# A change to a kernel

A Trainium2 kernel in Tile. Each change is traced through the code before it is run; then its result is given, and at the end why.

## The inputs

From the reference program:

~~~python
D_MODEL = 1024
BATCH = 1
SEQ = 256
DEPTH = 2
ATT_HEADS = 8
ATT_HEAD_DIM = 64
ATT_WIDTH = ATT_HEADS * ATT_HEAD_DIM
MOBA_BLOCK = 256
MOBA_TOPK = 3
MOBA_Q_CHUNK = 32
RET_HEADS = 4
RET_HEAD_DIM = 128
RET_WIDTH = RET_HEADS * RET_HEAD_DIM
RET_CHUNK = 128
ROPE_BASE = 10000.0
IN_PROJ_WIDTH = 3 * ATT_WIDTH + 4 * RET_WIDTH
D_FF = 2816
N_EXPERTS = 8
TOP_K = 2
EXPERT_D_FF = 2816
MOE_GROUP = 128
EPS = 1e-6
kernel_name = "hymba_moba_retnet_moe_adaln"
_drawn_inputs = setup_inputs
def setup_inputs(seed: int = 0) -> dict:
    key = jax.random.key(seed)
    ks = jax.random.split(key, 20)
    n_dense = (DEPTH + 1) // 2
    n_moe = DEPTH // 2
    D = D_MODEL
    def nrm(k, shape, scale):
        return jax.random.normal(k, shape, jnp.float32) * scale
    return {
        "x": nrm(ks[0], (BATCH, SEQ, D), 1.0),
        "c": nrm(ks[1], (BATCH, D), 1.0),
        "norm_mix_g": 1.0 + nrm(ks[2], (DEPTH, D), 0.05),
        "norm_ffn_g": 1.0 + nrm(ks[3], (DEPTH, D), 0.05),
        "ada_w": nrm(ks[4], (DEPTH, D, 6 * D), 0.5 * D ** -0.5),
        "ada_b": nrm(ks[5], (DEPTH, 6 * D), 0.02),
        "w_in": nrm(ks[6], (DEPTH, D, IN_PROJ_WIDTH), D ** -0.5),
        "w_out": nrm(ks[7], (DEPTH, ATT_WIDTH + RET_WIDTH, D), (ATT_WIDTH + RET_WIDTH) ** -0.5),
        "att_out_g": 1.0 + nrm(ks[8], (DEPTH, ATT_WIDTH), 0.05),
        "ret_out_g": 1.0 + nrm(ks[9], (DEPTH, RET_WIDTH), 0.05),
        "ffn_w_gate": nrm(ks[10], (n_dense, D, D_FF), D ** -0.5),
        "ffn_w_up": nrm(ks[11], (n_dense, D, D_FF), D ** -0.5),
        "ffn_w_down": nrm(ks[12], (n_dense, D_FF, D), D_FF ** -0.5),
        "router_w": nrm(ks[13], (n_moe, D, N_EXPERTS), D ** -0.5),
        "moe_w_gate": nrm(ks[14], (n_moe, N_EXPERTS, D, EXPERT_D_FF), D ** -0.5),
        "moe_w_up": nrm(ks[15], (n_moe, N_EXPERTS, D, EXPERT_D_FF), D ** -0.5),
        "moe_w_down": nrm(ks[16], (n_moe, N_EXPERTS, EXPERT_D_FF, D), EXPERT_D_FF ** -0.5),
        "final_norm_g": 1.0 + nrm(ks[17], (D,), 0.05),
    }
def setup_inputs(seed=0):
    import zlib
    import numpy as np
    out = dict(_drawn_inputs(seed))
    spreads = {}
    factors = {'ret_out_g': 3.415, 'att_out_g': 3.289, 'norm_ffn_g': 3.251}
    for name, (base, spread) in spreads.items():
        noise = np.random.default_rng([zlib.crc32(name.encode()), seed]).standard_normal(out[name].shape)
        drawn = base * np.exp(spread * noise) if base else spread * noise
        out[name] = __import__('jax').numpy.asarray(drawn.astype(out[name].dtype))
    for name, factor in factors.items():
        out[name] = (out[name] * factor).astype(out[name].dtype)
    return out
~~~

## The kernel

This version passes the check below. Parts that the changes do not touch are left out, as marked.

~~~python
import math
from contextlib import ExitStack
import numpy as np
import concourse.bass as bass
import concourse.tile as tile
from concourse import mybir
from concourse._compat import with_exitstack
F32 = mybir.dt.float32
F32R = mybir.dt.float32r
BF = mybir.dt.bfloat16
I32 = mybir.dt.int32
U32 = mybir.dt.uint32
AF = mybir.ActivationFunctionType
OP = mybir.AluOpType
AX = mybir.AxisListType
D = 1024
KD = 8
NF = 11
NE = 8
EPS = 1e-6
RAW_BUFS = 5
SH1, SC1, G1, SH2, SC2, G2 = range(6)
IN_COLS = {"q_a": 0, "k_a": 512, "v_a": 1024, "q_r": 1536, "k_r": 2048, "v_r": 2560, "g_r": 3072}
IN_ORDER = ("v_a", "v_r", "q_a", "k_a", "q_r", "k_r", "g_r")
def _interleave(pe, ada):
    out, j = [], 0
    for i, u in enumerate(pe):
        out.append(u)
        while j < len(ada) and (j + 1) * len(pe) <= (i + 1) * len(ada):
            out.append(ada[j])
            j += 1
    return out + ada[j:]
def unit_list():
    def ada(l, *vs):
        return [("ada", l, v, u) for v in vs for u in range(4)]
    def w_in(l, order=IN_ORDER):
        us = []
        for n in order:
            kind = "qk" if n in ("q_a", "k_a") else "in"
            us += [(kind, l, IN_COLS[n], h) for h in range(2)]
        return us
    def swiglu(e):
        us = [("gu", e, 0, 0), ("gu", e, 0, 1)]
        for c in range(NF):
            if c + 1 < NF:
                us += [("gu", e, c + 1, 0), ("gu", e, c + 1, 1)]
            us.append(("dn", e, c, 0))
        return us
    def w_out(l):
        return [("out", l, p, n) for p in range(2) for n in range(2)]
    us = []
    for j in range(4):
        us += [("ada0", 0, 0, j), ("ada0", 0, 1, j), ("vq", 0, 0, j)]
        if j % 2:
            us.append(("in", 0, IN_COLS["k_a"], j // 2))
    us += _interleave(w_in(0, ("v_r", "q_r", "k_r", "g_r")), ada(0, G1, SH2, SC2)) + w_out(0)
    us += _interleave(swiglu(-1), ada(0, G2) + ada(1, SH1, SC1, G1, SH2, SC2))
    us += _interleave(w_in(1), ada(1, G2)) + w_out(1)
    for e in range(NE):
        us += swiglu(e)
    return us
UNITS = unit_list()
N_MAIN = len(UNITS)
C_C, C_NMG, C_NFG, C_AG, C_RG, C_RW, C_AB = 0, 8, 24, 40, 48, 56, 120
N_COLS = 216
K_ID, K_COS, K_SIN, K_DM, K_TRI, K_IOTA, K_I8, K_FOLD = 0, 128, 384, 640, 1664, 1792, 1920, 1928
N_K = K_FOLD + 64
@with_exitstack
def tile_hymba_moba_retnet_moe_adaln(
    ctx: ExitStack,
    tc: tile.TileContext,
    x: bass.AP,
    w: bass.AP,
    ada_b: bass.AP,
    cols: bass.AP,
    final_g: bass.AP,
    kf: bass.AP,
    kb: bass.AP,
    out: bass.AP,
):
    nc = tc.nc
    V, S, PE, PL = nc.vector, nc.scalar, nc.tensor, nc.gpsimd
    cst = ctx.enter_context(tc.tile_pool(name="cst", bufs=1))
    sb = ctx.enter_context(tc.tile_pool(name="sb", bufs=1))
    pp = ctx.enter_context(tc.tile_pool(name="pp", bufs=1, space=bass.MemoryType.PSUM))
    ctx.enter_context(tc.manual_schedule())
    def big(tag, shape, dt=F32, bufs=1):
        return sb.tile(shape, dt, tag=tag, name=tag, bufs=bufs)
    def small(n, tag, bufs=2, dt=F32):
        return sb.tile([128, n], dt, tag=tag, name=tag, bufs=bufs)
    class Ring:
        def __init__(self, tiles):
            self.tiles, self.i = tiles, 0
        def __call__(self):
            t = self.tiles[self.i % len(self.tiles)]
            self.i += 1
            return t
    def pool_bank():
        return pp.tile([128, 512], F32, tag="mm", name="mm", bufs=4)
    src = {"mm": pool_bank}
    def bank(tag="mm"):
        if tag == "mm":
            return src["mm"]()
        return pp.tile([128, 512], F32, tag=tag, name=tag, bufs=1)
    raws = [cst.tile([128, 2048], F32, name=f"raw{i}") for i in range(RAW_BUFS)]
    his = [cst.tile([128, 2048], F32R, name=f"hi{i}") for i in range(3)]
    los = [cst.tile([128, 2048], F32R, name=f"lo{i}") for i in range(3)]
    acc_t, acc_done = {}, []
    class Stream:
        dma = split = part = ready = used = held = 0
        def copy(self):
            o = Stream()
            o.__dict__.update(self.__dict__)
            return o
        def load(self):
            if self.dma < N_MAIN:
                nc.sync.dma_start(raws[self.dma % RAW_BUFS], w[self.dma])
                self.dma += 1
        def can_step(self):
            if self.split >= N_MAIN:
                return False
            return UNITS[self.split][0].startswith("ada") or self.ready < self.used + 3 - self.held
        def step(self):
            u = UNITS[self.split]
            t = raws[self.split % RAW_BUFS]
            p = self.part
            last = 1
            if u[0] == "ada":
                _, l, v, q = u
                if q == 0 and p == 0:
                    acc_t[l, v] = big("acc", [128, D], F32, 2)
                    if v in (G1, G2):
                        gates[l, v] = big("gate", [128, D], F32, 2)
                        nc.scalar.dma_start(gates[l, v], bass.AP(tensor=ada_b.tensor,
                                                                 offset=ada_b.offset + (6 * l + v) * D,
                                                                 ap=[[0, 128], [1, D]]))
                mul_acc(acc_t[l, v], t[:, p * D:(p + 1) * D], 2 * q + p)
                if q == 3 and p == 1:
                    acc_done.append((l, v, self.used + 2))
            elif u[0] == "ada0":
                _, _, h, j = u
                mul_acc(acc_t[j], t[:, p * 512:(p + 1) * 512], 4 * h + p)
                last = 3
            else:
                c = slice(p * D, (p + 1) * D)
                hi, lo = his[self.ready % 3][:, c], los[self.ready % 3][:, c]
                S.activation(hi, t[:, c], AF.Copy)
                V.tensor_tensor(lo, t[:, c], hi.bitcast(F32), OP.subtract)
                self.ready += p
            self.part += 1
            if p == last:
                self.part = 0
                self.split += 1
                self.load()
        def get(self, n=1):
            self.held = 0
            while self.ready < self.used + n:
                self.step()
            us = [(his[(self.used + i) % 3], los[(self.used + i) % 3]) for i in range(n)]
            self.used += n
            self.held = n
            return us
    cur = {"st": Stream()}
    def get(n=1):
        us = cur["st"].get(n)
        return us if n > 1 else us[0]
    def pump(n=1, free=0):
        st = cur["st"]
        st.held -= free
        if n and st.ready <= st.used and st.held < 2:
            n += 1
        for _ in range(n):
            if st.can_step():
                st.step()
    def mul_acc(a, wt, k):
        if k == 0:
            V.tensor_scalar(a, wt, csilu[:, 0:1], None, op0=OP.mult)
        else:
            V.scalar_tensor_tensor(a, wt, csilu[:, k:k + 1], a, op0=OP.mult, op1=OP.add)
    xs = cst.tile([128, 2, D], F32)
    ct = cst.tile([128, N_COLS], F32)
    kt = cst.tile([128, N_K], F32)
    kbt = cst.tile([128, 256], BF)
    S.dma_start(ct, cols)
    S.dma_start(kt[:, 0:128], kf[:, 0:128])
    xr = x.rearrange("(t p) d -> p t d", p=128)
    for t in range(2):
        nc.sync.dma_start(xs[:, t], xr[:, t])
    for _ in range(RAW_BUFS):
        cur["st"].load()
    ident = kt[:, K_ID:K_ID + 128]
    cosb = kt[:, K_COS:K_COS + 256].rearrange("p (t c) -> p t c", t=2)
    sinb = kt[:, K_SIN:K_SIN + 256].rearrange("p (t c) -> p t c", t=2)
    dmask = kt[:, K_DM:K_DM + 1024].rearrange("p (h c) -> p h c", h=4)
    tri = kt[:, K_TRI:K_TRI + 128]
    iota = kt[:, K_IOTA:K_IOTA + 128]
    iota8 = kt[:, K_I8:K_I8 + 8]
    fold = kt[:, K_FOLD:K_FOLD + 64]
    identb = kbt[:, 0:128]
    cmask = kbt[:, 128:256]
    ones = cst.tile([128, 128], F32)
    PL.memset(ones, 1.0)
    mhalf = cst.tile([128, 8], F32)
    PL.memset(mhalf, -0.5)
    for p in range(2):
        a = big("acc", [128, D], F32, 2)
        for q in range(2):
            acc_t[2 * p + q] = a[:, 512 * q:512 * q + 512]
    csilu = cst.tile([128, 8], F32)
    S.activation(csilu, ct[:, C_C:C_C + 8], AF.Silu)
    gates = {}
    ab = {(l, i): cst.tile([128, 16], F32, name=f"ab{l}{i}") for l in range(2) for i in range(2)}
    def bias_cols(l, v, ps, k0, k1):
        t = ab[l, 0 if v < 3 else 1]
        b0 = C_AB + 48 * l + 8 * v
        bias = ct[:, b0 + k0:b0 + k1]
        if v in (SH1, SH2):
            V.tensor_tensor(t[:, 8 + k0:8 + k1], ps, bias, OP.add)
        else:
            g0 = (C_NMG if v == SC1 else C_NFG) + 8 * l
            V.scalar_tensor_tensor(t[:, k0:k1], ps, 1.0, bias, op0=OP.add, op1=OP.add)
            V.tensor_tensor(t[:, k0:k1], t[:, k0:k1], ct[:, g0 + k0:g0 + k1], OP.mult)
    def red_cols(l, v):
        a = acc_t[l, v]
        ps = bank()
        for k in range(KD):
            PE.matmul(ps[:, k:k + 1], a[:, k * 128:(k + 1) * 128], ones[:, 0:1], start=True, stop=True)
        bias_cols(l, v, ps[:, 0:8], 0, 8)
    def red_gate(l, v):
        a, g = acc_t[l, v], gates[l, v]
        for n in range(2):
            c = slice(n * 512, (n + 1) * 512)
            ps = bank()
            PE.matmul(ps, ones, a[:, c], start=True, stop=True)
            V.tensor_tensor(g[:, c], ps, g[:, c], OP.add)
    def flush_acc(now=False):
        while acc_done and (now or acc_done[0][2] <= cur["st"].used):
            l, v, _ = acc_done.pop(0)
            (red_gate if v in (G1, G2) else red_cols)(l, v)
            if (l, v) == (1, SC2):
                router_prep()
    def rstd(ss, n, width):
        v = small(8, "rv", 4)
        r = small(8, "rr", 4)
        V.tensor_scalar(v[:, :n], ss[:, :n], 1.0 / width, EPS, op0=OP.mult, op1=OP.add)
        PL.tensor_tensor(r[:, :n], v[:, :n], mhalf[:, :n], op=OP.pow)
        return r
    def x_rstd(t):
        ss = small(3, "ss", 4)
        for n in range(2):
            j = big("wp", [128, 512], F32, 4)
            S.activation(j, xs[:, t, n * 512:(n + 1) * 512], AF.Square, accum_out=ss[:, n:n + 1])
        V.tensor_tensor(ss[:, 2:3], ss[:, 0:1], ss[:, 1:2], OP.add)
        return rstd(ss[:, 2:3], 1, D)
    def x_scale(t, r, eng=None):
        xn = []
        for b in range(2):
            xb = big("wf", [128, 512], F32, 3)
            src_x = xs[:, t, b * 512:(b + 1) * 512]
            if eng is S:
                S.activation(xb, src_x, AF.Copy, scale=r[:, 0:1])
            else:
                V.tensor_scalar(xb, src_x, r[:, 0:1], None, op0=OP.mult)
            xn.append(xb)
        return xn
    def x_transpose(t, xn):
        bs = []
        for b in range(2):
            ps = bank(("da", "db", "dc", "dd")[2 * t + b])
            for k in range(4):
                PE.transpose(ps[:, k * 128:(k + 1) * 128], xn[b][:, k * 128:(k + 1) * 128], ident)
            bs.append(ps)
        return bs
    def split_store(hf, hi, lo):
        V.tensor_copy(hi, hf)
        V.tensor_tensor(lo, hf, hi.bitcast(F32), OP.subtract)
    def norm_affine(bs, t, key, hh, hl):
        a = ab[key]
        for b in range(2):
            hf = big("wp", [128, 4, 128], F32, 4)
            for k in range(4):
                kk = 4 * b + k
                S.activation(hf[:, k, :], bs[b][:, k * 128:(k + 1) * 128], AF.Identity,
                             bias=a[:, 8 + kk:9 + kk], scale=a[:, kk:kk + 1])
            sl = (slice(None), slice(4 * b, 4 * b + 4), slice(t * 128, (t + 1) * 128))
            split_store(hf, hh[sl], hl[sl])
    def mm3(ps, xh, xl, wh, wl, first, last):
        PE.matmul(ps, xh, wh, start=first, stop=False)
        PE.matmul(ps, xh, wl, start=False, stop=False)
        PE.matmul(ps, xl, wh, start=False, stop=last)
    def cut(u, k):
        return u[0].rearrange("p (k n) -> p k n", k=k), u[1].rearrange("p (k n) -> p k n", k=k)
    fills = []
    def tick(n=1):
        if fills:
            f = fills.pop(0)
            if f is not None:
                f()
        pump(n)
    def hT_pair(tag_h="H", tag_l="L"):
        return big(tag_h, [128, 8, 256], F32R), big(tag_l, [128, 8, 256], F32R)
    def residual(t, n, ps, g):
        c = slice(n * 512, (n + 1) * 512)
        tmp = big("wp", [128, 512], F32, 4)
        V.tensor_tensor(tmp, ps, g[:, c], OP.mult)
        V.tensor_tensor(xs[:, t, c], xs[:, t, c], tmp, OP.add)
    def mixer(l, hh, hl, begin, after):
        def tok(t, k):
            return hh[:, k, t * 128:(t + 1) * 128], hl[:, k, t * 128:(t + 1) * 128]
        def tok_unit(ps, u, half, t):
            wh, wl = cut(u, 4)
            for kk in range(4):
                k = 4 * half + kk
                xh, xl = tok(t, k)
                mm3(ps[t], xh, xl, wh[:, kk], wl[:, kk], k == 0, k == 7)
                if kk % 2:
                    tick()
        def tok_chunk(ps=None, halves=(0, 1)):
            ps = ps or [bank(), bank()]
            for half in halves:
                u = get()
                for t in range(2):
                    tok_unit(ps, u, half, t)
                flush_acc()
            return ps
        def tr_evac(dst, m0, ps, scale):
            S.activation(dst[:, m0:m0 + 2, :], ps.rearrange("p (m n) -> p m n", m=2), AF.Copy, scale=scale)
        def tr_mm(o, wh, wl, c, k, kk, skip=False):
            PE.matmul(o, wh[:, kk, c], hh[:, k, :], start=k == 0 and not skip, stop=False, skip_group_check=True)
            PE.matmul(o, wl[:, kk, c], hh[:, k, :], start=False, stop=False, skip_group_check=True)
            PE.matmul(o, wh[:, kk, c], hl[:, k, :], start=False, stop=k == 7, skip_group_check=True)
        def tr_chunk(dst, scale):
            for half in range(2):
                ps = bank()
                u = get()
                wh, wl = cut(u, 8)
                for m in range(2):
                    for k in range(8):
                        tr_mm(ps[:, m * 256:(m + 1) * 256], wh, wl, slice(m * 128, (m + 1) * 128), k, k)
                        if k % 4 == 3:
                            pump()
                tr_evac(dst, 2 * half, ps, scale)
                flush_acc()
        u1 = big("U1", [128, 2, 2, 512])
        va, oa = u1[:, 0], u1[:, 1]
        u0 = big("U0", [128, 2, 4, 256])
        qT, kT = u0[:, 0], u0[:, 1]
        def put(dst, ps, func=AF.Copy):
            for t in range(2):
                S.activation(dst[:, t], ps[t], func)
        if l == 0:
            pv = [bank("da"), bank("db")]
            pq = [bank("dc"), bank("dd")]
            pk = [bank(), bank()]
            for j in range(4):
                u = begin(j)
                wh, wl = cut(u, 2)
                for part in range(3):
                    wp = (wh, wl, wh)[part]
                    for kk in range(2):
                        k = 2 * j + kk
                        for t in range(2):
                            PE.matmul(pv[t], tok(t, k)[part // 2], wp[:, kk, 0:512],
                                      start=k == 0 and part == 0, stop=k == 7 and part == 2)
                for m in range(4):
                    for kk in range(2):
                        k = 2 * j + kk
                        tr_mm(pq[m // 2][:, (m % 2) * 256:(m % 2) * 256 + 256], wh, wl,
                              slice(512 + m * 128, 640 + m * 128), k, kk, skip=m % 2 == 1)
                if j % 2 == 0:
                    mid0(j)
                else:
                    u = get()
                    wh, wl = cut(u, 4)
                    for m in range(4):
                        for kk in range(4):
                            k = 2 * (j - 1) + kk
                            tr_mm(pk[m // 2][:, (m % 2) * 256:(m % 2) * 256 + 256], wh, wl,
                                  slice(m * 128, (m + 1) * 128), k, kk, skip=m % 2 == 1)
                        if m == 1 and kk == 3:
                            mid0(j)
            put(va, pv)
            for m in range(2):
                tr_evac(qT, 2 * m, pq[m], 0.125)
                tr_evac(kT, 2 * m, pk[m], 1.0)
            first = None
        else:
            pv, pr = [bank(), bank()], [bank(), bank()]
            us = get(3)
            for t in range(2):
                for half in range(2):
                    tok_unit(pv, us[half], half, t)
                if t == 0:
                    begin(1)
                tok_unit(pr, us[2], 0, t)
            pump(4, 3)
            put(va, pv)
            first = pr
# ... lines 399 to 403 left out
        def att_s(h):
            pb, pr = (h % 2) * 64, h // 2
            ps = bank(("da", "db")[h % 2])
            q, k = qT[pb:pb + 64, pr, :], kT[pb:pb + 64, pr, :]
            PE.matmul(ps[:, 0:128], q[:, 0:128], k[:, 0:128], start=True, stop=False, skip_group_check=True)
# ... lines 409 to 413 left out
            V.tensor_reduce(m[:, 1:2], ps[:, 128:384], AX.X, OP.max, negate=True)
            p = big("oh" if h % 2 else "fl", [128, 384], F32, 2)
            S.activation(p[:, 0:128], ps[:, 0:128], AF.Exp, bias=m[:, 0:1], accum_out=sums[:, h:h + 1])
            S.activation(p[:, 128:384], ps[:, 128:384], AF.Exp, bias=m[:, 1:2], accum_out=sums[:, 8 + h:9 + h])
            Pt[h] = p
        def att_t(h):
            ps = bank(("dc", "dd")[h % 2])
            p = Pt.pop(h)
            for b in range(3):
                PE.transpose(ps[:, b * 128:(b + 1) * 128], p[:, b * 128:(b + 1) * 128], ident)
            pT = big("fh", [128, 384], F32, 2)
            S.activation(pT, ps[:, 0:384], AF.Copy)
            TPt[h] = (ps, pT)
        def att_pv(h):
            ps, pT = TPt.pop(h)
            vs = slice(h * 64, (h + 1) * 64)
            PE.matmul(ps[:, 384:448], pT[:, 0:128], va[:, 0, vs], start=True, stop=True)
            PE.matmul(ps[:, 448:512], pT[:, 128:256], va[:, 0, vs], start=True, stop=False)
            PE.matmul(ps[:, 448:512], pT[:, 256:384], va[:, 1, vs], start=False, stop=True)
            V.reciprocal(rs[:, h:h + 9:8], sums[:, h:h + 9:8])
            for t in range(2):
                i = 8 * t + h
                S.activation(oa[:, t, vs], ps[:, 384 + 64 * t:448 + 64 * t], AF.Copy, scale=rs[:, i:i + 1])
        def att_step(i):
            def f():
                if i < 8:
                    att_s(i)
                if 0 <= i - 2 < 8:
                    att_t(i - 2)
                if 0 <= i - 3 < 8:
                    att_pv(i - 3)
            return f
        u4 = {}
        def att_norm():
            ss = small(2, "ssa", 1)
            for t in range(2):
                j = big("wp", [128, 512], F32, 4)
                S.activation(j, oa[:, t, :], AF.Square, accum_out=ss[:, t:t + 1])
            r = rstd(ss, 2, 512)
            for t in range(2):
                V.tensor_scalar(oa[:, t, :], oa[:, t, :], r[:, t:t + 1], None, op0=OP.mult)
        def head_out(srct, t, ps, hi, lo, g0):
            for k in range(4):
                PE.transpose(ps[:, k * 128:(k + 1) * 128], srct[:, t, k * 128:(k + 1) * 128], ident)
            hf = big("wp", [128, 4, 128], F32, 4)
            for k in range(4):
                S.activation(hf[:, k, :], ps[:, k * 128:(k + 1) * 128], AF.Copy, scale=ct[:, g0 + k:g0 + k + 1])
            split_store(hf, hi[:, :, t * 128:(t + 1) * 128], lo[:, :, t * 128:(t + 1) * 128])
        def att_out(t):
            def f():
                if t == 0:
                    u4["a"] = big("U4", [128, 2, 4, 256], F32R)
                o = u4["a"]
                head_out(oa, t, bank(("dc", "dd")[t]), o[:, 0], o[:, 1], C_AG + 4 * l)
            return f
        att = [att_step(i) for i in range(11)] + [att_norm, None, None, att_out(0), att_out(1)]
        def rotary(dst, ps):
            put(dst, ps)
            for t in range(2):
                d4 = dst[:, t].rearrange("p (h c) -> p h c", h=4)
                tmp = big("wp", [128, 4, 128], F32, 4)
                V.tensor_tensor(tmp[:, :, 0:64], d4[:, :, 64:128],
                                sinb[:, t, None, 0:64].to_broadcast([128, 4, 64]), OP.mult)
                V.tensor_tensor(tmp[:, :, 64:128], d4[:, :, 0:64],
                                sinb[:, t, None, 64:128].to_broadcast([128, 4, 64]), OP.mult)
                V.tensor_tensor(d4, d4, cosb[:, t, None, :].to_broadcast([128, 4, 128]), OP.mult)
                V.tensor_tensor(d4, d4, tmp, OP.add)
        rT, sT, inn = {}, {}, {}
        def ret_t(h):
            ps = bank(("da", "db")[h % 2])
            c = slice(h * 128, (h + 1) * 128)
            for i, (s, t) in enumerate(((qr, 0), (qr, 1), (kr, 0), (kr, 1))):
                PE.transpose(ps[:, i * 128:(i + 1) * 128], s[:, t, c], ident)
            r = big("wp", [128, 512], F32, 4)
            S.activation(r, ps, AF.Copy)
            rT[h] = r
        def ret_s(h):
            ps = bank(("dc", "dd")[h % 2])
            r = rT.pop(h)
            PE.matmul(ps[:, 0:256], r[:, 256:384], r[:, 0:256], start=True, stop=True)
            PE.matmul(ps[:, 256:384], r[:, 384:512], r[:, 128:256], start=True, stop=True)
            s = big("fl" if h < 2 else "wf", [128, 384], F32, 2 if h < 2 else 3)
            V.tensor_tensor(s[:, 0:256], ps[:, 0:256], dmask[:, h, :], OP.mult)
            V.tensor_tensor(s[:, 256:384], ps[:, 256:384], dmask[:, h, 0:128], OP.mult)
            sT[h] = s
        def ret_step(i):
            def f():
                if i < 4:
                    ret_t(i)
                if 0 <= i - 1 < 4:
                    ret_s(i - 1)
            return f
        def ret_inner(h):
            if h == 0:
                inn[0], inn[1] = bank("da"), bank("db")
            s = sT.pop(h)
            c = slice(h * 128, (h + 1) * 128)
            PE.matmul(inn[0][:, c], s[:, 0:128], vr[:, 0, c], start=True, stop=True)
            PE.matmul(inn[1][:, c], s[:, 128:256], vr[:, 0, c], start=True, stop=False)
            PE.matmul(inn[1][:, c], s[:, 256:384], vr[:, 1, c], start=False, stop=True)
        rr = {}
        def ret_stats():
            ss = small(8, "ssr", 1)
            for t in range(2):
                j = big("wp", [128, 512], F32, 4)
                for h in range(4):
                    c = slice(h * 128, (h + 1) * 128)
                    S.activation(j[:, c], inn[t][:, c], AF.Square, accum_out=ss[:, 4 * t + h:4 * t + h + 1])
            rr[0] = rstd(ss, 8, 128)
        def ret_mult(t):
            for h in range(4):
                c = slice(h * 128, (h + 1) * 128)
                V.scalar_tensor_tensor(orr[:, t, c], inn[t][:, c], rr[0][:, 4 * t + h:4 * t + h + 1], gr[:, t, c],
                                       op0=OP.mult, op1=OP.mult)
        def ret_out(t):
            if t == 0:
                u4["r"] = big("U0", [128, 2, 4, 256], F32R)
            o = u4["r"]
            head_out(orr, t, bank(("dc", "dd")[t]), o[:, 0], o[:, 1], C_RG + 4 * l)
        att = [None, None] + att
        if l == 0:
            fills.extend(att)
            put(vr, tok_chunk())
        else:
            put(vr, tok_chunk(first, (1,)))
            tr_chunk(qT, 0.125)
            tr_chunk(kT, 1.0)
            fills.extend(att)
        u2 = big("U2", [128, 2, 2, 512])
        qr, kr = u2[:, 0], u2[:, 1]
        orr = qr
        rotary(qr, tok_chunk())
        rotary(kr, tok_chunk())
        fills.extend(ret_step(i) for i in range(5))
        fills.extend([lambda: (ret_inner(0), ret_inner(1)), lambda: (ret_inner(2), ret_inner(3)), ret_stats])
        put(gr, tok_chunk(), AF.Silu)
        pw = {(t, n): bank() for n in range(2) for t in range(2)}
        def out_unit(t, n, o, u, first, last, f=None):
            wh, wl = cut(u, 4)
            c = slice(t * 128, (t + 1) * 128)
            for k in range(4):
                mm3(pw[t, n], o[:, 0, k, c], o[:, 1, k, c], wh[:, k], wl[:, k], first and k == 0, last and k == 3)
                if f is not None and k % 2:
                    f()
        while len(fills) > 4:
            tick()
        ua = get()
        for t in range(2):
            out_unit(t, 0, u4["a"], ua, True, False, tick)
        while fills:
            tick()
        flush_acc(True)
        ub, uc, ud = get(3)
        g = gates[l, G1]
        ret_mult(0)
        ret_mult(1)
        out_unit(0, 1, u4["a"], ub, True, False)
        ret_out(0)
        out_unit(1, 1, u4["a"], ub, True, False)
        pump(2, 1)
        ret_out(1)
        out_unit(0, 0, u4["r"], uc, False, True)
        residual(0, 0, pw[0, 0], g)
        out_unit(0, 1, u4["r"], ud, False, True)
        residual(0, 1, pw[0, 1], g)
        after(0)
        out_unit(1, 0, u4["r"], uc, False, True)
        after(1)
        pump(2, 1)
        residual(1, 0, pw[1, 0], g)
        out_unit(1, 1, u4["r"], ud, False, True)
        residual(1, 1, pw[1, 1], g)
        after(2)
        pump(2, 1)
    class Norm:
        def __init__(self, key):
            self.key, self.r, self.b, self.h = key, {}, {}, None
        def stats(self, t, eng=None):
            self.r[t] = x_scale(t, x_rstd(t), eng)
        def trans(self, t):
            self.b[t] = x_transpose(t, self.r[t])
        def affine(self, t):
            if self.h is None:
                self.h = hT_pair()
            norm_affine(self.b[t], t, self.key, *self.h)
        def after(self, i):
            if i == 0:
                self.stats(0)
            elif i == 1:
                self.trans(0)
                self.affine(0)
            else:
                self.stats(1)
        def late(self, i):
            if i == 1:
                self.trans(1)
                self.affine(1)
        def tok(self, t):
            hh, hl = self.h
            c = slice(t * 128, (t + 1) * 128)
            return hh[:, :, c], hl[:, :, c]
    def gu_pass(ps, xh, xl, u, half):
        wh, wl = cut(u, 4)
        for kk in range(4):
            k = 4 * half + kk
            mm3(ps, xh[:, k], xl[:, k], wh[:, kk], wl[:, kk], k == 0, k == 7)
            if kk % 2:
                pump()
    ring = {
        "wf": lambda: big("wf", [128, 512], F32, 3),
        "fh": lambda: big("fh", [128, 512], F32R, 2),
        "fl": lambda: big("fl", [128, 512], F32R, 2),
        "wp": lambda: big("wp", [128, 512], F32, 4),
    }
    def gu_evac(ps):
        f = ring["wf"]()
        S.activation(f[:, 0:256], ps[:, 0:256], AF.Silu)
        V.tensor_tensor(f[:, 256:512], f[:, 0:256], ps[:, 256:512], OP.mult)
        return f
    def gu_trans(fs):
        n = len(fs)
        ps = bank()
        p4 = ps[:, :256 * n].rearrange("p (k t c) -> p k t c", k=2, t=n)
        for t, f in enumerate(fs):
            for k in range(2):
                PE.transpose(p4[:, k, t, :], f[:, 256 + k * 128:384 + k * 128], ident)
        fh, fl = ring["fh"]()[:, :256 * n], ring["fl"]()[:, :256 * n]
        pv = ps[:, :256 * n]
        S.activation(fh, pv, AF.Copy)
        V.tensor_tensor(fl, pv, fh.bitcast(F32), OP.subtract)
        return fh.rearrange("p (k t c) -> p k t c", k=2, t=n), fl.rearrange("p (k t c) -> p k t c", k=2, t=n)
    def down_mm(dn, fh, fl, u, c):
        wh, wl = cut(u, 2)
        for j in range(2):
            ns = slice(j * 512, (j + 1) * 512)
            for k in range(2):
                mm3(dn[j], fh[:, k], fl[:, k], wh[:, k, ns], wl[:, k, ns], c == 0 and k == 0, c == NF - 1 and k == 1)
            pump()
    def dense_ffn(nm, after):
        dn = [[bank("da"), bank("db")], [bank("dc"), bank("dd")]]
        fs, ft = {}, {}
        def evac(c, pss):
            fs[c] = [gu_evac(ps) for ps in pss]
        def gu(c, pss, halves):
            for half in halves:
                u = get()
                for t in range(2):
                    gu_pass(pss[t], *nm.tok(t), u, half)
                    if half == 1 and c == NF - 1:
                        fs.setdefault(c, []).append(gu_evac(pss[t]))
                if half == halves[0]:
                    ft[c - 1] = gu_trans(fs.pop(c - 1))
                flush_acc()
            if c < NF - 1:
                evac(c, pss)
        def down(c, t, u):
            if t is not None and c == NF - 1:
                fh, fl = ft[c, t]
                down_mm(dn[t], fh[:, :, 0], fl[:, :, 0], u, c)
            else:
                fh, fl = ft[c]
                for tt in range(2) if t is None else (t,):
                    down_mm(dn[tt], fh[:, :, tt], fl[:, :, tt], u, c)
        us = get(3)
        p0, p1 = [bank(), bank()], [bank(), bank()]
        for t in range(2):
            for half in range(2):
                gu_pass(p0[t], *nm.tok(t), us[half], half)
            fs.setdefault(0, []).append(gu_evac(p0[t]))
            if t == 0:
                nm.late(1)
            gu_pass(p1[t], *nm.tok(t), us[2], 0)
        pump(2, 3)
        gu(1, p1, (1,))
        down(0, None, get())
        for c in range(1, NF - 2):
            gu(c + 1, [bank(), bank()], (0, 1))
            down(c, None, get())
            flush_acc()
        gu(NF - 1, [bank(), bank()], (0, 1))
        c = NF - 1
        flush_acc(True)
        u9, u10 = get(2)
        g = gates[0, G2]
        for t in range(2):
            ft[c, t] = gu_trans([fs[c][t]])
            down(c - 1, t, u9)
            if t == 1:
                pump(2, 1)
                after(1)
            down(c, t, u10)
            residual(t, 0, dn[t][0], g)
            residual(t, 1, dn[t][1], g)
            after(0 if t == 0 else 2)
    rp = {}
    def router_prep():
        a = ab[1, 1]
        rw = ct[:, C_RW:C_RW + 64].rearrange("p (k e) -> p k e", e=8)
        aw = cst.tile([128, 8, 8], F32, name="aw")
        V.tensor_tensor(aw, rw, a[:, 0:8, None].to_broadcast([128, 8, 8]), OP.mult)
        ps = bank()
        for k in range(8):
            PE.matmul(ps[:, 0:8], a[:, 8 + k:9 + k].to_broadcast([128, 128]), rw[:, k, :], start=k == 0, stop=k == 7)
        bw = cst.tile([128, 8], F32, name="bw")
        V.tensor_copy(bw, ps[:, 0:8])
        rp["aw"], rp["bw"] = aw, bw
    hh, hl = hT_pair()
    xT = big("U4", [128, 8, 256])
    hf0 = big("wp", [128, 2, 256], F32, 4)
    def ada0(j):
        st = cur["st"]
        while st.split <= UNITS.index(("ada0", 0, 1, j)):
            st.step()
    def red0(j):
        ps = bank()
        for i in range(4):
            PE.matmul(ps[:, i:i + 1], acc_t[j][:, i * 128:(i + 1) * 128], ones[:, 0:1], start=True, stop=True)
        bias_cols(0, SH1, ps[:, 0:2], 2 * j, 2 * j + 2)
        bias_cols(0, SC1, ps[:, 2:4], 2 * j, 2 * j + 2)
    def begin0(j):
        a = ab[0, 0]
        if j == 0:
# ... lines 736 to 744 left out
            red0(0)
        u = get()
        for k in range(2 * j, 2 * j + 2):
            ac, bc = a[:, k:k + 1], a[:, 8 + k:9 + k]
# ... lines 749 to 753 left out
    def mid0(j):
        if j < 3:
            ada0(j + 1)
            red0(j + 1)
        if j == 2:
            S.dma_start(kt[:, 128:N_K], kf[:, 128:N_K])
            S.dma_start(kbt, kb)
# ... lines 761 to 765 left out
    rt = cst.tile([128, 96], F32)
    lg, m8, msk = rt[:, 0:16], rt[:, 16:32], rt[:, 32:48]
    idf, wts, tw, pos = rt[:, 48:52], rt[:, 52:60], rt[:, 60:76], rt[:, 76:92]
    idx = cst.tile([128, 16], U32)
    sel = cst.tile([128, 2, 2, 8], F32)
    rmo = {}
    def moe_stats(t):
        rmo[t] = x_rstd(t)
    def moe_logits(t):
# ... lines 775 to 777 left out
        for b in range(2):
            ps = bank(("da", "db", "dc", "dd")[2 * t + b])
            for k in range(4):
                kk = 4 * b + k
                PE.transpose(ps[:, k * 128:(k + 1) * 128], xs[:, t, kk * 128:(kk + 1) * 128], ident)
            S.activation(xT[:, 4 * b:4 * b + 4, t * 128:(t + 1) * 128], ps.rearrange("p (k c) -> p k c", k=4), AF.Copy)
        ps = bank("dc" if t == 0 else "da")
        for k in range(8):
            PE.matmul(ps[:, 0:8], xT[:, k, t * 128:(t + 1) * 128], rp["aw"][:, k, :], start=k == 0, stop=k == 7)
# ... lines 787 to 794 left out
    def moe_xn(t):
        if t == 0:
            xnh[0] = big("U1", [128, 2, D], F32R)
            xnl[0] = big("U3", [128, 2, D], F32R)
        S.activation(xnh[0][:, t], xs[:, t], AF.Copy, scale=rmo[t][:, 0:1])
        V.scalar_tensor_tensor(xnl[0][:, t], xs[:, t], rmo[t][:, 0:1], xnh[0][:, t].bitcast(F32),
                               op0=OP.mult, op1=OP.subtract)
    def moe_after(i):
        if i == 0:
            moe_stats(0)
        elif i == 1:
            moe_logits(0)
        else:
            moe_stats(1)
            moe_xn(0)
# ... lines 810 to 813 left out
    ps = bank()
# ... lines 815 to 820 left out
    cnt = cst.tile([128, 1], F32)
    cnti = cst.tile([128, 9], I32)
    V.tensor_copy(cnti[:, 0:8], ps[:, 16:24])
    V.tensor_reduce(cnt, ps[:, 16:24], AX.X, OP.max)
    V.tensor_copy(cnti[:, 8:9], cnt)
    dns = [[bank("da"), bank("db")], [bank("dc"), bank("dd")]]
    src["mm"] = Ring([pool_bank() for _ in range(4)])
    ring["wf"] = Ring([big("wf", [128, 512], F32, 3) for _ in range(3)])
    ring["fh"] = Ring([big("fh", [128, 512], F32R, 2) for _ in range(2)])
# ... lines 830 to 844 left out
    for o in ohp:
        PL.tensor_copy(o[:, 0, 0:1], ones[:, 0:1])
    for t in src["mm"].tiles + dns[0] + dns[1]:
        V.memset(t[:, 0:1], 0.0)
    def onehots(p):
        o = ohp[p % 2]
        for t in range(2):
            for i in range(2):
                c = 8 * t + 2 * p + i
                V.tensor_scalar(o[:, t, i * 128:(i + 1) * 128], iota, pos[:, c:c + 1], msk[:, c:c + 1],
                                op0=OP.is_equal, op1=OP.mult)
    def gather_mm(r, k, o0, o1):
        c = slice(k * 128, (k + 1) * 128)
        PE.matmul(r, xnh[:, 0, c], o0, start=True, stop=False)
        PE.matmul(r, xnl[:, 0, c], o0, start=False, stop=False)
        PE.matmul(r, xnh[:, 1, c], o1, start=False, stop=False)
        PE.matmul(r, xnl[:, 1, c], o1, start=False, stop=True)
    def gather(p, b):
        o = ohp[p % 2]
        ps = bank()
        hh, hl = xgp[p % 2]
        hf = ring["wp"]().rearrange("p (k c) -> p k c", k=2)
        for j in range(2):
            gather_mm(ps[:, j * 256:(j + 1) * 256], 2 * b + j, o[:, 0], o[:, 1])
        for j in range(2):
            k = 2 * b + j
            S.activation(hf[:, j], ps[:, j * 256:(j + 1) * 256], AF.Identity,
                         bias=a2[:, 8 + k:9 + k], scale=a2[:, k:k + 1])
        split_store(hf, hh[:, 2 * b:2 * b + 2, :], hl[:, 2 * b:2 * b + 2, :])
    def softmax2():
        V.tensor_tensor(wts[:, 0:2], m8[:, 1:16:8], m8[:, 0:16:8], OP.subtract)
        S.activation(wts[:, 2:4], wts[:, 0:2], AF.Exp)
        V.tensor_scalar(wts[:, 4:6], wts[:, 2:4], 1.0, None, op0=OP.add)
        V.reciprocal(wts[:, 6:8], wts[:, 4:6])
        V.tensor_tensor(wts[:, 2:4], wts[:, 2:4], wts[:, 6:8], OP.mult)
        for t in range(2):
            s = slice(8 * t, 8 * t + 8)
            V.tensor_scalar(tw[:, s], sel[:, t, 0], wts[:, 6 + t:7 + t], None, op0=OP.mult)
            V.scalar_tensor_tensor(tw[:, s], sel[:, t, 1], wts[:, 2 + t:3 + t], tw[:, s],
                                   op0=OP.mult, op1=OP.add)
# ... lines 885 to 888 left out
    def y_evac(dn):
        for j in range(2):
            c = slice(j * 512, (j + 1) * 512)
            S.activation(ys[0][:, c], dn[j], AF.Copy)
            V.tensor_tensor(ys[1][:, c], dn[j], ys[0][:, c].bitcast(F32), OP.subtract)
    def slot_trans(o0, o1):
        ps = bank()
        PE.transpose(ps[:, 0:128], o0.bitcast(F32), ident)
        PE.transpose(ps[:, 128:256], o1.bitcast(F32), ident)
        S.activation(oTs, ps[:, 0:256], AF.Copy)
    def expert_slots(e):
        o = ohp[(e // 2) % 2]
        i = slice((e % 2) * 128, (e % 2) * 128 + 128)
        slot_trans(o[:, 0, i], o[:, 1, i])
    def combine(e, t, n):
        ps = bank()
        c = slice(n * 512, (n + 1) * 512)
        ts = slice(t * 128, (t + 1) * 128)
        PE.matmul(ps, oTs[:, ts], ys[0][:, c], start=True, stop=False)
        PE.matmul(ps, oTs[:, ts], ys[1][:, c], start=False, stop=True)
        i = 8 * t + e
        V.scalar_tensor_tensor(facc[:, t, c], ps, tw[:, i:i + 1], facc[:, t, c], op0=OP.mult, op1=OP.add)
    oo = ring["fl"].tiles[0][:, 256:512].rearrange("p (t c) -> p t c", t=2)
    fo = Ring([f[:, 256:512].rearrange("p (k c) -> p k c", k=2) for f in ring["fh"].tiles])
    def over_slots(e, base):
        for t in range(2):
            c = 8 * t + e
            p1 = rt[:, 92 + t:93 + t]
            V.tensor_scalar(p1, pos[:, c:c + 1], -float(base), None, op0=OP.add)
            for i in range(2):
                V.tensor_scalar(oo[:, t, i * 64:(i + 1) * 64], iota[:, 0:64], p1, msk[:, c:c + 1],
                                op0=OP.is_equal, op1=OP.mult)
    def over_gather(b):
        ps = bank()
        hf = ring["wp"]()[:, 0:256].rearrange("p (k c) -> p k c", k=4)
        for j in range(4):
            gather_mm(ps[:, j * 64:(j + 1) * 64], 4 * b + j, oo[:, 0, 0:64], oo[:, 1, 0:64])
        for j in range(4):
            k = 4 * b + j
            S.activation(hf[:, j], ps[:, j * 64:(j + 1) * 64], AF.Identity,
                         bias=a2[:, 8 + k:9 + k], scale=a2[:, k:k + 1])
        split_store(hf, xo[:, 4 * b:4 * b + 4, 0:64], xo[:, 4 * b:4 * b + 4, 64:128])
    def over_gu(ps, u, half):
        wh, wl = cut(u, 4)
        for kk in range(4):
            k = 4 * half + kk
            PE.matmul(ps, xo[:, k], wh[:, kk], start=k == 0, stop=False)
            PE.matmul(ps, xo[:, k], wl[:, kk], start=False, stop=k == 7)
    def over_evac(ps):
        f = ring["wp"]()
        S.activation(f, ps, AF.Copy)
        return f
    def over_trans(f):
        ps = bank()
        for i in range(4):
            PE.matmul(ps[:, i * 64:(i + 1) * 64], f[:, i * 128:(i + 1) * 128], fold, start=True, stop=True)
        s = ring["wf"]()
        S.activation(s[:, 0:128], ps[:, 0:128], AF.Silu)
        V.tensor_tensor(s[:, 128:256], s[:, 0:128], ps[:, 128:256], OP.mult)
        f2 = fo()
        split_store(s[:, 128:256].rearrange("p (k c) -> p k c", k=2), f2[:, :, 0:64], f2[:, :, 64:128])
        return f2
    def over_down(dn, f2, u, c):
        wh, wl = cut(u, 2)
        for j in range(2):
            ns = slice(j * 512, (j + 1) * 512)
            for k in range(2):
                PE.matmul(dn[j], f2[:, k], wh[:, k, ns], start=c == 0 and k == 0, stop=False)
                PE.matmul(dn[j], f2[:, k], wl[:, k, ns], start=False, stop=c == NF - 1 and k == 1)
    def expert(e, over):
# ... lines 959 to 968 left out
        if e % 2 == 1 and e < NE - 1:
            p = e // 2 + 1
            fills.extend([] if over else [None] * 8)
            fills.append(lambda: onehots(p))
            for b in range(4):
# ... lines 974 to 980 left out
        def gu(c):
            ps = bank()
            po = bank() if over else None
            for half in range(2):
                u = get()
                gu_pass(ps, xh, xl, u, half)
                if half == 0 and c - 1 in fs:
                    ft[c - 1] = gu_trans([fs.pop(c - 1)])
                if over:
                    over_gu(po, u, half)
                    if half == 0 and c - 1 in os:
                        ot[c - 1] = over_trans(os.pop(c - 1))
                else:
                    tick(0)
            fs[c] = gu_evac(ps)
# ... lines 996 to 998 left out
        for c in range(NF):
# ... lines 1000 to 1003 left out
            if c in os:
                ot[c] = over_trans(os.pop(c))
            u = get()
            fh, fl = ft.pop(c)
            down_mm(dn, fh[:, :, 0], fl[:, :, 0], u, c)
# ... lines 1009 to 1042 left out
            def raw(kind, c, h):
                i = UNITS.index((kind, e, c, h), first)
                t = raws[n_raw[0] % RAW_BUFS]
                j = n_raw[0] % 3
                n_raw[0] += 1
                nc.sync.dma_start(t, w[i])
                S.activation(his[j], t, AF.Copy)
                V.tensor_tensor(los[j], t, his[j].bitcast(F32), OP.subtract)
                return his[j], los[j]
# ... lines 1052 to 1063 left out
    S.dma_start(fg, bass.AP(tensor=final_g.tensor, offset=final_g.offset, ap=[[0, 128], [1, D]]))
    g = gates[1, G2]
    xo2 = big("L", [128, 2, D])
    for t in range(2):
# ... lines 1068 to 1074 left out
def pack_weights(inputs):
    ada, w_in, w_out = inputs["ada_w"], inputs["w_in"], inputs["w_out"]
    res = np.empty((len(UNITS), 128, 2048), np.float32)
    for i, (kind, a, b, c) in enumerate(UNITS):
        if kind == "ada":
            blk = ada[a, 256 * c:256 * c + 256, b * D:(b + 1) * D].reshape(2, 128, D)
        elif kind == "ada0":
            rows = slice(512 * b, 512 * b + 512)
            d = res[i].reshape(128, 4, 2, 256)
            for j, v in enumerate((SH1, SC1)):
                c0 = v * D + 256 * c
                d[:, :, j] = ada[0, rows, c0:c0 + 256].reshape(4, 128, 256).transpose(1, 0, 2)
            continue
        elif kind == "vq":
            rows = slice(256 * c, 256 * c + 256)
            d = res[i].reshape(128, 2, 2, 512)
            for j, n in enumerate(("v_a", "q_a")):
                d[:, :, j] = w_in[a, rows, IN_COLS[n]:IN_COLS[n] + 512].reshape(2, 128, 512).transpose(1, 0, 2)
            continue
        elif kind == "in":
            blk = w_in[a, 512 * c:512 * c + 512, b:b + 512].reshape(4, 128, 512)
        elif kind == "qk":
            blk = w_in[a, :, b + 256 * c:b + 256 * c + 256].reshape(8, 128, 256)
        elif kind == "out":
            blk = w_out[a, 512 * b:512 * b + 512, 512 * c:512 * c + 512].reshape(4, 128, 512)
        else:
            if a < 0:
                wg, wu, wd = (inputs["ffn_w_" + n][0] for n in ("gate", "up", "down"))
            else:
                wg, wu, wd = (inputs["moe_w_" + n][0, a] for n in ("gate", "up", "down"))
            if kind == "gu":
# ... lines 1106 to 1114 left out
def pack_cols(inputs):
    res = np.empty((128, N_COLS), np.float32)
    def put(c, a):
        res[:, c:c + a.size // 128] = a.reshape(-1, 128).T
    put(C_C, inputs["c"])
    put(C_NMG, inputs["norm_mix_g"])
    put(C_NFG, inputs["norm_ffn_g"])
    put(C_AG, inputs["att_out_g"])
    put(C_RG, inputs["ret_out_g"])
    put(C_AB, inputs["ada_b"])
    res[:, C_RW:C_RW + 64] = inputs["router_w"][0].reshape(8, 128, 8).transpose(1, 0, 2).reshape(128, 64)
    return res
# ... lines 1127 to 1151 left out
def kernel(**inputs):
# ... lines 1153 to 1166 left out
    args = [nc.dram_tensor(n, a.shape, mybir.dt.from_np(a.dtype), kind="ExternalInput").ap()
            for n, a in arrays.items()]
    args.append(nc.dram_tensor("out_0_dram", (256, D), F32, kind="ExternalOutput").ap())
# ... lines 1170 to 1174 left out
~~~

## The check

Each version is built for the chip and then run in the instruction-level simulator with its race detector on. The run must end, and the outputs must be finite and agree with the reference within bounds. A version can fail by a data race, a semaphore race, a deadlock, NaN or inf, wrong values, a read of memory that it has not written, or a refusal by the build. The simulator fills memory that was never written with NaN and refuses most reads of bytes that still belong to an earlier tile. Tile gives a tile its slot at its first write; tiles of one tag take their slots in the order in which the code first writes them, while other ready work may be reordered; a deadlock over slots is found when the kernel is built. The race detector takes semaphore waits and drains, with what follows from them, as order. Queue order serves between TensorE's matmuls and transposes, except in the row-tile case below; on another engine it does not order a compute instruction's write after an earlier compute instruction's read, whatever the distance. It also counts as data races, when nothing orders them, two engines on one PSUM bank and 32-partition quadrant, reads included; two matmuls from different row tiles of one tiling mode into one bank and quadrant; and two Pool instructions in which different Q7 cores both read or both write the same 16 partitions, the cores being counted from each operand's start partition. A wait on an engine's compute instruction covers its earlier compute instructions. Most reads of SBUF or PSUM bytes last written under another tensor's name are refused, padding included.

## Change 1, to the kernel above

~~~diff
--- before.py
+++ after.py
@@ -53,7 +53,9 @@
         us += [("ada0", 0, 0, j), ("ada0", 0, 1, j), ("vq", 0, 0, j)]
         if j % 2:
             us.append(("in", 0, IN_COLS["k_a"], j // 2))
-    us += _interleave(w_in(0, ("v_r", "q_r", "k_r", "g_r")), ada(0, G1, SH2, SC2)) + w_out(0)
+    us += _interleave(w_in(0, ("v_r", "q_r", "k_r", "g_r")), ada(0, G1, SH2))
+    a, wo = ada(0, SC2), w_out(0)
+    us += wo[:1] + a[:2] + wo[1:2] + a[2:] + wo[2:]
     us += _interleave(swiglu(-1), ada(0, G2) + ada(1, SH1, SC1, G1, SH2, SC2))
     us += _interleave(w_in(1), ada(1, G2)) + w_out(1)
     for e in range(NE):
@@ -563,14 +565,15 @@
         while fills:
             tick()
         flush_acc(True)
-        ub, uc, ud = get(3)
+        ub = get()
         g = gates[l, G1]
         ret_mult(0)
         ret_mult(1)
         out_unit(0, 1, u4["a"], ub, True, False)
         ret_out(0)
         out_unit(1, 1, u4["a"], ub, True, False)
-        pump(2, 1)
+        uc, ud = get(2)
+        flush_acc(True)
         ret_out(1)
         out_unit(0, 0, u4["r"], uc, False, True)
         residual(0, 0, pw[0, 0], g)
~~~

### Trace

1. The hunks, in order.
   - Hunk 1 (`unit_list`): only eight `ada` units (G1, SH2) are interleaved with the eight layer-0 `w_in` units. The four (0,SC2) units go between the `out` units: out0, two SC2, out1, two SC2, out2, out3. It touches `UNITS`, the raw ring and tag "acc" (2 bufs).
   - Hunk 2 (`mixer`, both layers): `get(3)` becomes `get()`. `pump(2, 1)` after the second `ub` product becomes `get(2)` plus a second `flush_acc(True)`. It touches hi/lo slots, `held` and, through `red_cols`, tag "mm" (4 PSUM banks).

2. Do the units still match their consumers? `w_out` yields (p,n) = (0,0),(0,1),(1,0),(1,1). `ua`, `ub`, `uc`, `ud` take them in that order, since `get` counts only units that raise `ready`. `enumerate(UNITS)` in `pack_weights` follows the list, so the weights move with it (that function is partly left out). This closes.

3. Hi/lo slots: `get()` for `ub` holds one unit. Both `ub` products are emitted before `get(2)` resets `held`. `uc` and `ud` then hold two, and the two remaining `pump(2, 1)` calls free one each, the first after the last `uc` product. This closes.

4. Does SC2 take an "acc" slot too early? It follows G1 and SH2 and needs G1's slot. G1's last step comes with `used` at most 4, so its threshold is at most 6. `flush_acc()` after the sixth unit emits `red_gate(0, G1)`. out0 needs `ready` 8 < `used`+3−1, so `used` ≥ 7. The slot's reader is therefore emitted before SC2's first write.

5. Which flush emits `red_cols(0, SC2)`? Count half-unit steps from the start of `w_in`. The printed layer-0 branch ends with a bare `u = get()` and no pump (begin0 is partly left out, as are five lines after `mid0`), so `ready == used` there. The first `get` brings S=2. Each unit has four ticks, and a tick takes one extra step while `ready <= used`.
   - used=1: S=4, 6, 7, 8 (ready 2).
   - used=2: 10, 11, 12, 13 (ready 3).
   - used=3: 15, 16, 17, 18 (ready 5).
   - used=4: 22; used=5: 26; used=6: 30 (ready 8).
   - used=7: 34, out0 done (ready 9).
   - used=8: 38, SC2 units 0 and 1 done.
   - used=9 (`ua`): 40 by the extra step, out1 done; then 41, 42, 43.

   SC2's last step is number 44.

6. Could another tick supply step 44 before the first flush? `att` has 11+5+2 = 18 fills, and the v_r, q_r and k_r chunks make 24 ticks, so it empties. The next eight fills are popped by the eight g_r ticks. Both `while` loops then tick zero times. `ub = get()` finds `ready` 10 ≥ 9+1 and steps nothing. The `ub` products have no `f`. So step 44 runs inside `get(2)`, which appends (0,SC2), and the second `flush_acc(True)` calls `red_cols(0, SC2)`.

7. Which PSUM bank does it get? `red_cols` does `ps = bank()`, tag "mm", `bufs=4`. By then `pw[0,0]` and `pw[1,0]` were written by the `ua` products, `pw[0,1]` and `pw[1,1]` by the `ub` products. All four were called with `last` False and await the `u4["r"]` half. So the four slots are occupied by live tiles. At the first flush only two were written, so a bank was free there.

8. What frees a slot? The earliest release is that of `pw[0,0]`, after `residual(0, 0, ...)` reads it. That read follows `out_unit(0, 0, u4["r"], uc, ...)`, emitted on PE after the `red_cols` matmuls. The kernel enters `tc.manual_schedule()`, so PE keeps the written order: the `red_cols` matmul waits for a slot, and the products that would free it stand behind it on the same queue. This is a cycle. Only a scheduler that moved these products ahead would escape.

9. Layer 1: `w_out(1)` has no `ada` unit inside, and G2's accumulator ends before it. The first flush clears `acc_done`, so the second is empty. `get(2)` there is sound.

10. Values: `after(1)` reads `ab[0,1]` in `norm_affine`, after the second flush in program order, so the SC2 columns would be in time. No race or unwritten read appears.

11. The one fault is the fifth "mm" tile requested while four accumulations stay open. It is met at build, ahead of any run. The forecast is a slot deadlock; what remains uncertain is a hidden pump supplying the single missing step, or reordering.

Verdict before the run: it deadlocks (chance of passing: 9 in 100).

### Result

The version deadlocked.

~~~text
DeadlockException: Deadlock detected!
Tile mm_1259 (needed by I-1260, InstMatmult from kernel.py::229) is waiting for a slot of tag 'mm' (without tag= or offset=, a tile's tag is its name) of pool 'pp' (bufs=4); all of that tag's slots are held by mm_1155, mm_1156, mm_1157, mm_1158.
If the tiles on a line above must be live at the same time, raise bufs= for their tag or give some of them another tag.
  line 1173, in kernel: with tile.TileContext(nc) as tc:
~~~

## Trying a fix

Steps 7 and 8 found this: `mm_1259` is the `bank()` of `red_cols(0, SC2)`, and `mm_1155` to `mm_1158` are the four `pw` tiles, filling `bufs=4`. The second `flush_acc(True)` must follow the residual that frees `pw[0, 0]`, yet precede `after(1)`, which reads SC2's columns.

~~~diff
--- before.py
+++ after.py
@@ -574,5 +574,4 @@
         out_unit(1, 1, u4["a"], ub, True, False)
         uc, ud = get(2)
-        flush_acc(True)
         ret_out(1)
         out_unit(0, 0, u4["r"], uc, False, True)
@@ -580,4 +579,5 @@
         out_unit(0, 1, u4["r"], ud, False, True)
         residual(0, 1, pw[0, 1], g)
+        flush_acc(True)
         after(0)
         out_unit(1, 0, u4["r"], uc, False, True)
~~~

At the moved flush `pw[0, 0]` and `pw[0, 1]` have had their last reads written, so `red_cols` waits only on earlier work and adds no cycle. SC2's columns are still written before `affine(0)`. Its accumulator lives a little longer, but no later accumulator claims that slot in between: `get(2)` stops at the last `out` unit. The remaining risk is a second slot fault over "acc" in the dense units, or something in left-out lines. Chance of passing: 88 in 100.

The patched version passed the check.

The run confirms that a slot of "mm" is free at the moved flush and that SC2's columns come in time; the patched version was not run on a chip. It cures the fault. It gives up doing the reduction before `ret_out(1)` and the first two `u4["r"]` products. The cause's "must follow the residual" is false: `bank("db")` would also serve, since `ret_mult(1)` has already read `inn[1]`.

## Why change 1 failed

A tile takes a slot of its tag at its first write, and at most `bufs` tiles of a tag can be live, here four by `bufs=4`. The rule comes from the check's text and the message. Before the change the SC2 units lay among the `w_in` units, so their reduction was flushed before `ub` opened the last two `pw` tiles. The first `flush_acc(True)` still keeps "mm" safely, because only two `pw` tiles are written there.

On a chip. The build stops while the instructions are being ordered, so no program exists and nothing reaches a chip.

The trace in hindsight. Steps 5 to 8 decided it. The step counts recompute: SC2's last step is 44, step 43 is reached in `ua`, and `get(2)` supplies 44.

Step 4 has one false count: "after the sixth unit". By step 5's own counts G1's last step is 16, at used=3, so its threshold is 5 and the flush after the fifth unit emits `red_gate(0, G1)`. Its conclusion stands.

Step 5's start, `ready == used`, leaned on partly unprinted lines, and step 8 guessed that manual scheduling keeps the written order. The message settles what hung on both, though not the exact start: the waiting request came after all `pw` tiles were written, and nothing was moved ahead to free one. The doubts of step 11 are closed.

To carry over. When a change moves a reduction or flush to a new place, count the tiles of its PSUM tag that are already written and whose last use is still to come there. If they fill `bufs`, check that the use that frees a slot does not itself stand behind the new request.
